# A change to a kernel

A Trainium2 kernel in Tile. Each change is traced through the code before it is run; then its result is given, and at the end why.

## The reference

~~~python
import math
import jax, jax.numpy as jnp
from jax import lax
import numpy as np
D_MODEL = 1024
BATCH = 1
SEQ = 512
DEPTH = 2
HEAD_DIM = 64
A_GROUPS = ((128, 1), (512, 4), (2048, 16))
A_HEADS_PER_GROUP = 4
A_HEADS = A_HEADS_PER_GROUP * len(A_GROUPS)
A_WIDTH = A_HEADS * HEAD_DIM
B_HEADS = D_MODEL // HEAD_DIM
B_WIDTH = B_HEADS * HEAD_DIM
N_A = DEPTH // 2
N_B = DEPTH - N_A
D_FF = 2816
CONV_W = 3
ROPE_DIM = HEAD_DIM // 4
ROPE_THETA = 500000.0
BLK = 128
EPS = 1e-6
NEG = -1e30
kernel_name = "yoco_dilated_fox_convffn_trunk"
def rms_norm(x, g):
    x32 = x.astype(jnp.float32)
    y = x32 * lax.rsqrt(jnp.mean(x32 * x32, axis=-1, keepdims=True) + EPS)
    return (y * g.astype(jnp.float32)).astype(x.dtype)
def rope_tables(T):
    pos = jnp.arange(T, dtype=jnp.float32)
    inv = ROPE_THETA ** (-jnp.arange(0, ROPE_DIM, 2, dtype=jnp.float32) / ROPE_DIM)
    ang = pos[:, None] * inv[None, :]
    return jnp.cos(ang), jnp.sin(ang)
def apply_rope(t, cos, sin):
    half = ROPE_DIM // 2
    c = cos[None, :, None, :].astype(t.dtype)
    s = sin[None, :, None, :].astype(t.dtype)
    x1 = t[..., :half]
    x2 = t[..., half:ROPE_DIM]
    return jnp.concatenate([x1 * c - x2 * s, x2 * c + x1 * s, t[..., ROPE_DIM:]], axis=-1)
def banded_attention(q, k, v, n_back):
    N, L, H, D = q.shape
    nb = L // BLK
    qb = q.reshape(N, nb, BLK, H, D)
    kb = k.reshape(N, nb, BLK, H, D)
    vb = v.reshape(N, nb, BLK, H, D)
    def with_prev(t):
        prev = jnp.pad(t[:, :-1], ((0, 0), (1, 0), (0, 0), (0, 0), (0, 0)))
        return jnp.concatenate([prev, t], axis=2)
    kc, vc = with_prev(kb), with_prev(vb)
    s = jnp.einsum('nbqhd,nbkhd->nbhqk', qb, kc).astype(jnp.float32) * (D ** -0.5)
    rel = (jnp.arange(BLK)[:, None] + BLK) - jnp.arange(2 * BLK)[None, :]
    band = (rel >= 0) & (rel <= n_back)
    has_prev = (jnp.arange(nb)[:, None, None] > 0) | (jnp.arange(2 * BLK)[None, None, :] >= BLK)
    mask = band[None] & has_prev
    s = jnp.where(mask[None, :, None], s, NEG)
    m = jnp.max(s, axis=-1, keepdims=True)
    p = jnp.exp(s - m)
    l = jnp.sum(p, axis=-1, keepdims=True)
    o = jnp.einsum('nbhqk,nbkhd->nbqhd', (p / l).astype(v.dtype), vc)
    lse = (m + jnp.log(l))[..., 0]
    return o.reshape(N, L, H, D), lse.transpose(0, 1, 3, 2).reshape(N, L, H)
def dilated_mixer(xn, w_qkv, w_o, cos, sin):
    B, T, _ = xn.shape
    qkv = xn @ w_qkv
    q, k, v = jnp.split(qkv, 3, axis=-1)
    q = apply_rope(q.reshape(B, T, A_HEADS, HEAD_DIM), cos, sin)
    k = apply_rope(k.reshape(B, T, A_HEADS, HEAD_DIM), cos, sin)
    v = v.reshape(B, T, A_HEADS, HEAD_DIM)
    G = A_HEADS_PER_GROUP
    outs, lses = [], []
    for g, (window, r) in enumerate(A_GROUPS):
        L = T // r
        Lp = -(-L // BLK) * BLK
        def gather(t):
            t = t[:, :, g * G:(g + 1) * G].reshape(B, L, r, G, HEAD_DIM)
            t = t.transpose(0, 2, 1, 3, 4).reshape(B * r, L, G, HEAD_DIM)
            return jnp.pad(t, ((0, 0), (0, Lp - L), (0, 0), (0, 0)))
        o, lse = banded_attention(gather(q), gather(k), gather(v), window // r)
        o = o[:, :L].reshape(B, r, L, G, HEAD_DIM).transpose(0, 2, 1, 3, 4).reshape(B, T, G, HEAD_DIM)
        lse = lse[:, :L].reshape(B, r, L, G).transpose(0, 2, 1, 3).reshape(B, T, G)
        outs.append(o)
        lses.append(lse)
    alpha = jax.nn.softmax(jnp.stack(lses, axis=0), axis=0)
    o = jnp.concatenate([outs[g] * alpha[g][..., None].astype(outs[g].dtype)
                         for g in range(len(A_GROUPS))], axis=2)
    return o.reshape(B, T, A_WIDTH) @ w_o
def fox_mixer(xn, w_q, w_o, k, v, c):
    B, T, _ = xn.shape
    q = (xn @ w_q).reshape(B, T, B_HEADS, HEAD_DIM)
    c_t = c.transpose(0, 2, 1)
    scale = HEAD_DIM ** -0.5
    outs = []
    for i in range(T // BLK):
        q0, q1 = i * BLK, (i + 1) * BLK
        s = jnp.einsum('bqhd,bkhd->bhqk', q[:, q0:q1], k[:, :q1]).astype(jnp.float32) * scale
        s = s + (c_t[:, :, q0:q1, None] - c_t[:, :, None, :q1])
        causal = jnp.arange(q0, q1)[:, None] >= jnp.arange(q1)[None, :]
        s = jnp.where(causal, s, NEG)
        p = jax.nn.softmax(s, axis=-1).astype(v.dtype)
        outs.append(jnp.einsum('bhqk,bkhd->bqhd', p, v[:, :q1]))
    o = jnp.concatenate(outs, axis=1)
    return o.reshape(B, T, B_WIDTH) @ w_o
def conv_ffn(xn, w_up, cw, cb, w_down):
    a = xn @ w_up
    T = a.shape[1]
    ap = jnp.pad(a, ((0, 0), (CONV_W - 1, 0), (0, 0)))
    a = sum(ap[:, j:j + T] * cw[j] for j in range(CONV_W)) + cb
    gate, val = jnp.split(a, 2, axis=-1)
    return (jax.nn.gelu(gate, approximate=True) * val) @ w_down
def setup_inputs(seed: int = 0) -> dict:
    key = jax.random.key(seed)
    ks = jax.random.split(key, 14)
    def nrm(k, shape, fan_in):
        return jax.random.normal(k, shape, jnp.float32) * fan_in ** -0.5
    return {
        "x": jax.random.normal(ks[0], (BATCH, SEQ, D_MODEL), jnp.float32),
        "norm_gains": 1.0 + 0.05 * jax.random.normal(ks[1], (DEPTH, 4, D_MODEL), jnp.float32),
        "w_qkv_a": nrm(ks[2], (N_A, D_MODEL, 3 * A_WIDTH), D_MODEL),
        "w_o_a": nrm(ks[3], (N_A, A_WIDTH, D_MODEL), A_WIDTH),
        "w_q_b": nrm(ks[4], (N_B, D_MODEL, B_WIDTH), D_MODEL),
        "w_o_b": nrm(ks[5], (N_B, B_WIDTH, D_MODEL), B_WIDTH),
        "kv_norm": 1.0 + 0.05 * jax.random.normal(ks[6], (D_MODEL,), jnp.float32),
        "w_kvf": nrm(ks[7], (D_MODEL, 2 * B_WIDTH + B_HEADS), D_MODEL),
        "b_f": 3.0 + 0.5 * jax.random.normal(ks[8], (B_HEADS,), jnp.float32),
        "w_up": nrm(ks[9], (DEPTH, D_MODEL, 2 * D_FF), D_MODEL),
        "conv_w": nrm(ks[10], (DEPTH, CONV_W, 2 * D_FF), CONV_W),
        "conv_b": 0.01 * jax.random.normal(ks[11], (DEPTH, 2 * D_FF), jnp.float32),
        "w_down": nrm(ks[12], (DEPTH, D_FF, D_MODEL), D_FF),
    }
def reference(x, norm_gains, w_qkv_a, w_o_a, w_q_b, w_o_b, kv_norm, w_kvf, b_f,
              w_up, conv_w, conv_b, w_down):
    B, T, _ = x.shape
    cos, sin = rope_tables(T)
    h = x
    k_sh = v_sh = c_sh = None
    for l in range(DEPTH):
        g = norm_gains[l]
        if l < N_A:
            mix = dilated_mixer(rms_norm(h, g[0]), w_qkv_a[l], w_o_a[l], cos, sin)
        else:
            if l == N_A:
                kvf = rms_norm(h, kv_norm) @ w_kvf
                k_sh = kvf[..., :B_WIDTH].reshape(B, T, B_HEADS, HEAD_DIM)
                v_sh = kvf[..., B_WIDTH:2 * B_WIDTH].reshape(B, T, B_HEADS, HEAD_DIM)
                log_f = jax.nn.log_sigmoid((kvf[..., 2 * B_WIDTH:] + b_f).astype(jnp.float32))
                c_sh = jnp.cumsum(log_f, axis=1)
            j = l - N_A
            mix = fox_mixer(rms_norm(h, g[0]), w_q_b[j], w_o_b[j], k_sh, v_sh, c_sh)
        h = h + rms_norm(mix, g[1])
        f = conv_ffn(rms_norm(h, g[2]), w_up[l], conv_w[l], conv_b[l], w_down[l])
        h = h + rms_norm(f, g[3])
    return h
_drawn_inputs = setup_inputs
def setup_inputs(seed=0):
    import zlib
    import numpy as np
    out = dict(_drawn_inputs(seed))
    spreads = {}
    factors = {'conv_b': 4.734}
    for name, (base, spread) in spreads.items():
        noise = np.random.default_rng([zlib.crc32(name.encode()), seed]).standard_normal(out[name].shape)
        drawn = base * np.exp(spread * noise) if base else spread * noise
        out[name] = __import__('jax').numpy.asarray(drawn.astype(out[name].dtype))
    for name, factor in factors.items():
        out[name] = (out[name] * factor).astype(out[name].dtype)
    return out
~~~

## The kernel

This version passes the check below. Parts that the changes do not touch are left out, as marked.

~~~python
from contextlib import ExitStack
import concourse.bass as bass
import concourse.tile as tile
from concourse import mybir
from concourse.masks import make_identity
from concourse._compat import with_exitstack
F32 = mybir.dt.float32
F32R = mybir.dt.float32r
BF16 = mybir.dt.bfloat16
AF = mybir.ActivationFunctionType
ALU = mybir.AluOpType
D = 1024
# ... lines 13 to 71 left out
def trunk_kernel(ctx, tc, x, norm_gains, w_qkv_a, w_o_a, w_q_b, w_o_b, kv_norm, w_kvf, b_f,
                 w_up, conv_w, conv_b, w_down, rope, out):
    nc = tc.nc
    act, dve, pool, pe, sp = nc.scalar, nc.vector, nc.gpsimd, nc.tensor, nc.sync
# ... lines 76 to 151 left out
    def load_x(b):
        sp.dma_start(h[:, b, :], xv[b * 128:(b + 1) * 128, :])
    def load_gain(src, name):
        t = t4([128, D], name=name)
        sp.dma_start(t, bass.AP(tensor=src.tensor, offset=src.offset, ap=[[0, 128], [1, D]]))
# ... lines 157 to 160 left out
    sp.dma_start(g_row, norm_gains[0:1, 0, :])
# ... lines 162 to 176 left out
    sp.dma_start(rp, rope)
# ... lines 178 to 384 left out
    class Final:
# ... lines 386 to 389 left out
        def out(self, b):
            self.mix.add(b, H2, lambda s: sp.dma_start(outv[b * 128:(b + 1) * 128, s], h[:, b, s]))
# ... lines 392 to 413 left out
    def load_conv(l):
        rows = t2([44, 4, 128], name="cv_rows")
        for j in range(3):
            sp.dma_start(rows[:, j, :], conv_w[l, j].rearrange("(c p) -> c p", p=128))
        sp.dma_start(rows[:, 3, :], conv_b[l].rearrange("(c p) -> c p", p=128))
# ... lines 419 to 426 left out
    def down_sums(pairs, place, queue, lag, behind):
        live, n = [], len(pairs)
        for i in range(n + lag + behind):
            if i < n:
                l, j = pairs[i]
                a, b = place()
                live.append((a, b))
                r = w_down[l][j * 256:j * 256 + 256, :].rearrange("(c p) d -> c p d", p=128)
                sp.dma_start(a, r[0])
                sp.dma_start(b[:, 0:512], r[1, :, 512:1024])
                sp.dma_start(b[:, 512:1024], r[1, :, 0:512])
            if 0 <= i - lag < n:
                a, b = live[i - lag]
                dve.tensor_tensor(a[:, 0:512], a[:, 512:1024], a[:, 0:512], ALU.subtract)
                dve.tensor_tensor(a[:, 512:1024], b[:, 0:512], a[:, 512:1024], ALU.subtract)
                dve.tensor_tensor(b[:, 0:512], b[:, 0:512], a[:, 0:512], ALU.subtract)
                dve.tensor_tensor(b[:, 512:1024], b[:, 512:1024], b[:, 0:512], ALU.subtract)
            i -= lag + behind
            if i >= 0:
                l, j = pairs[i]
                for q, t in enumerate(live[i]):
                    queue.dma_start(dT[l][j, :, q * 1024:q * 1024 + 1024], t)
            yield
    def in_one():
# ... lines 451 to 454 left out
    def ffn(l, bd, cp, nxt, ahead):
# ... lines 456 to 546 left out
        def pair_load(j):
            if j < ND:
                acts[j] = k = t8([128, 1024], name="dact")
                sp.dma_start(k[:, 0:512], hD[2 * j])
                sp.dma_start(k[:, s2_], hD[2 * j + 1, :, 256:512])
# ... lines 552 to 566 left out
        def load_two(j):
            if j < ND:
                later2[j] = k, r4 = t4([128, 768], name="dact2"), t2([128, 512], name="dt4")
                sp.dma_start(k[:, 0:256], sD[j])
                sp.dma_start(k[:, 256:768], hD[2 * j + 1])
                sp.dma_start(r4, dT[l][j, :, 1536:2048])
# ... lines 573 to 701 left out
        before = None
        for c in range(2, NF):
            if c == NF - 4:
                pair_load(0)
            if c == NF - 3:
                sums = down_sums([(l, ND - 2), (l, ND - 1)], in_one, pool, 1, 0)
                next(sums)
            steps = weights(c + 2) if c + 2 < NF else iter(())
            banks = [bank([128, T], name="up") for _ in range(2)]
            if c in SEVEN:
# ... lines 712 to 724 left out
                next(steps)
# ... lines 726 to 731 left out
                next(steps)
                next(steps, None)
# ... lines 734 to 737 left out
                next(steps, None)
                dve.tensor_tensor(o3, o3, s12, ALU.add)
                next(steps, None)
                dve.tensor_tensor(o2, o2, s1, ALU.add)
            else:
                for s in range(2):
# ... lines 744 to 749 left out
                    if c == NF - 2:
                        next(sums)
# ... lines 752 to 756 left out
                    next(steps, None)
                    next(extra, None)
# ... lines 759 to 853 left out
    def stat_out():
        sp.dma_start(sd.rearrange("(b p) c -> p b c", p=128), st0)
    def stat_in():
        sp.dma_start(st[:, 0], sd.rearrange("(l r) c -> l r c", r=4))
# ... lines 858 to 910 left out
        ws = [[t.rearrange("p (k c) -> p k c", k=4) for t in W.get()] for _ in range(2)]
        for b in range(4):
            if b % 2 == 0:
                banks.append(bank([128, 2, 256], name="v_ps"))
            for kc in range(KD):
                wh, wl = ws[kc // 4]
                ah, al = ax(0, b, kc)
                mm3(banks[b // 2][:, b % 2, :], ah, al, wh[:, kc % 4, :], wl[:, kc % 4, :],
                    kc == 0, kc == KD - 1)
            if b == 1:
                V[0] = t4([128, 4, 256], name="V0")
            if b % 2:
                act.copy(V[0][:, b - 1:b + 1, :], banks[b // 2])
                for f in between[b // 2]:
                    f()
    def later(f, *a):
        return lambda: f(*a)
    L = later
    W.ahead = 1
    ws, qk_banks = {}, {}
    def norm0(b):
        xn[b] = normed(b, rstd_h(b), gain0)
    def transpose0(b):
        transpose_in(b, xn.pop(b), xT)
    def qk0(b, *pieces):
        if b not in qk_banks:
            qk_banks[b] = bank([128, T], name="qk_ps")
        for s in pieces:
            if s not in ws:
                ws[s] = [t.rearrange("p (k c) -> p k c", k=2) for t in W.get()]
            wh, wl = ws[s]
            for k in range(2):
                kc = 2 * s + k
                ah, al = ax(0, b, kc)
                mm3(qk_banks[b], ah, al, wh[:, k, :], wl[:, k, :], kc == 0, kc == KD - 1)
    norm0(0)
    W.split(1)
    transpose0(0)
    W.split(2)
    qk0(0, 0)
    norm0(1)
    qk0(0, 1)
    W.split(3)
    transpose0(1)
    qk0(0, 2)
    norm0(2)
    qk0(1, 0)
    W.split(4)
    qk0(1, 1, 2)
    transpose0(2)
    qk0(0, 3)
    norm0(3)
    qk0(1, 3)
    qk_post(0, 0, qk_banks[0])
    qk_post(0, 1, qk_banks[1])
    reorder(0, 1)
    qk0(2, 0, 1)
    transpose0(3)
    qk0(2, 2, 3)
    W.split(5)
    qk_post(0, 2, qk_banks[2])
    sums = down_sums([(1, 6), (1, 7), (1, 8)], in_two, sp, 2, 2)
    next(sums)
    qk0(3, 0, 1, 2, 3)
    W.ahead = 4
    W.split(6)
    qk_post(0, 3, qk_banks[3])
    next(sums)
    reorder(2, 3)
    def wide_proj(g, name, post, between):
        banks = [bank([128, T], name=name) for _ in range(4)]
        for s in range(4):
            w = W.get()
            wh, wl = (t.rearrange("p (k c) -> p k c", k=2) for t in w)
            for b in range(4):
                for k in range(2):
                    kc = 2 * s + k
                    ah, al = ax(g, b, kc)
                    mm3(banks[b], ah, al, wh[:, k, :], wl[:, k, :], kc == 0, kc == KD - 1)
                if s == 3:
# ... lines 991 to 1005 stand in the diff
        [L(p_transpose, 0, 0)],
        [L(scores, 0, 2), L(scores, 0, 3), L(p_transpose, 0, 1), L(next, sums)],
        [L(p_transpose, 0, 2), L(next, sums)],
        [stat_out, L(p_transpose, 0, 3), L(next, sums)]])
    wide_proj(2, "qk_ps", qk_post, [
        [L(qk_transpose, 1, 0), L(qk_transpose, 1, 1), L(next, sums)],
        [L(qk_transpose, 1, 2), L(scores, 1, 0), L(scores, 1, 1)],
        [L(qk_transpose, 1, 3), L(p_transpose, 1, 0)],
        [L(scores, 1, 2), L(scores, 1, 3), L(p_transpose, 1, 1), stat_in]])
    wide_proj(1, "v_ps", v_post, [
        [L(qk_transpose, 2, 0), L(qk_transpose, 2, 1), L(p_transpose, 1, 2)],
        [L(qk_transpose, 2, 2), L(qk_transpose, 2, 3), L(scores, 2, 0), L(scores, 2, 1), L(p_transpose, 1, 3)],
        [L(scores, 2, 2), L(scores, 2, 3), L(p_transpose, 2, 0)],
        [factors, L(p_transpose, 2, 1), L(p_transpose, 2, 2), L(p_transpose, 2, 3)]])
    for g in range(2):
        for pr in range(2):
            pv(g, pr)
    weigh(0, 0)
    weigh(0, 1)
    combine(0, 0)
    pv(2, 0)
    pv(2, 1)
    weigh(1, 0)
    combine(0, 1)
    weigh(1, 1)
    combine(1, 0)
    weigh(2, 0)
    combine(1, 1)
    weigh(2, 1)
    rows = load_conv(0)
    grow = t2([16, 128], name="g_rows")
    sp.dma_start(grow[0:8, :], kv_norm.rearrange("(k p) -> k p", p=128))
    sp.dma_start(grow[8:16, :], norm_gains[1, 0].rearrange("(k p) -> k p", p=128))
    gcol = sml.tile([128, 16], F32, tag="gcol", name="gcol", bufs=1)
    cp = []
    def late():
        combine(2, 0)
        combine(2, 1)
        cp.append(conv_columns(rows))
        pg = bank([128, 16], name="g_ps")
        pe.transpose(pg, grow, ident[:16, :16])
        dve.tensor_copy(gcol, pg)
    bd = Boundary(load_gain(norm_gains[0, 1], "gain01"), load_gain(norm_gains[0, 2], "gain02"), "xb")
    Proj(6, 4, lambda kc: (OT[kc // 2][:, 0, kc % 2, :], OT[kc // 2][:, 1, kc % 2, :])).finish(bd, 4, late)
    bd2 = SharedBoundary(load_gain(norm_gains[0, 3], "gain03"), gcol, "xk")
    ffn(0, bd, cp[0], bd2, 4)
    wf = t2([128, 8, 16], name="wf")
    sp.dma_start(wf, w_kvf[:, 2048:2064].rearrange("(k p) c -> p k c", p=128))
    wfh = sml.tile([128, 8, 16], F32R, tag="wfh", name="wfh", bufs=1)
    wfl = sml.tile([128, 8, 16], F32R, tag="wfl", name="wfl", bufs=1)
    dve.tensor_copy(wfh, wf)
    dve.tensor_tensor(wfl, wf, wfh.bitcast(F32), ALU.subtract)
    bfc = sml.tile([16, 1], F32, tag="bfc", name="bfc", bufs=1)
    sp.dma_start(bfc, b_f.rearrange("(p o) -> p o", o=1))
    kst = {}
    def halves(hh):
        own = slice(64 * hh, 64 * hh + 64)
        return own, slice(64 - 64 * hh, 128 - 64 * hh)
    def keys(c):
        o = bank([128, T], name="k_ps")
        feat_mm(W.get(), bd2.xT, o, ALL)
        if c % 2 == 0:
            kst[c // 2] = t8([128, 4, T], F32R, name=f"kst{c // 2}")
        ts = [kst[(2 * c + hh) // 4][:, (2 * c + hh) % 4, :] for hh in range(2)]
        for hh in range(2):
            own, _ = halves(hh)
            act.copy(ts[hh][own], o[own])
        for hh in range(2):
            own, other = halves(hh)
            dve.tensor_tensor(ts[hh][other], o[own], ts[hh][own].bitcast(F32), ALU.subtract)
    Vt = {}
    def values(banks, w, s, blocks):
        for b in blocks:
            for k in range(2):
                kc = 2 * s + k
                ah, al = xs(bd2.xT, kc, slice(b * 128, b * 128 + 128))
                mm3(banks[b], ah, al, w[0][:, k, :], w[1][:, k, :], kc == 0, kc == KD - 1)
    def value_weight():
        return [t.rearrange("p (k c) -> p k c", k=2) for t in W.get()]
    def keep_values(hf, b, o):
# ... lines 1086 to 1088 left out
    down1 = down_sums([(1, j) for j in range(6)], in_two, pool, 1, 0)
# ... lines 1090 to 1111 left out
    next(down1)
    cks = {}
    def load_ck(j):
        t = t4([128, 2, T], name="ck")
        s = cd[2 * j:2 * j + 2, :]
        sp.dma_start(t, bass.AP(tensor=s.tensor, offset=s.offset, ap=[[0, 128], [T, 2], [1, T]]))
# ... lines 1118 to 1179 left out
    for c in range(8):
# ... lines 1181 to 1186 left out
        if 1 <= c <= 5:
            next(gate)
        if c in (0, 1):
            next(down1)
        if c == 6:
            sp.dma_start(cd, c8)
# ... lines 1193 to 1198 left out
    for s in range(4):
        values(banks, value_weight(), s, range(4))
        next(down1, None)
# ... lines 1202 to 1373 left out
~~~

## The check

Each version is built for the chip and then run in the instruction-level simulator with its race detector on. The run must end, and the outputs must be finite and agree with the reference within bounds. A version can fail by a data race, a semaphore race, a deadlock, NaN or inf, wrong values, a read of memory that it has not written, or a refusal by the build. The simulator fills memory that was never written with NaN and refuses most reads of bytes that still belong to an earlier tile. Tile gives a tile its slot at its first write; tiles of one tag take their slots in the order in which the code first writes them, while other ready work may be reordered; a deadlock over slots is found when the kernel is built. The race detector takes semaphore waits and drains, with what follows from them, as order. Queue order serves between TensorE's matmuls and transposes, except in the row-tile case below; on another engine it does not order a compute instruction's write after an earlier compute instruction's read, whatever the distance. It also counts as data races, when nothing orders them, two engines on one PSUM bank and 32-partition quadrant, reads included; two matmuls from different row tiles of one tiling mode into one bank and quadrant; and two Pool instructions in which different Q7 cores both read or both write the same 16 partitions, the cores being counted from each operand's start partition. A wait on an engine's compute instruction covers its earlier compute instructions. Most reads of SBUF or PSUM bytes last written under another tensor's name are refused, padding included.

## Change 1, to the kernel above

~~~diff
--- before.py
+++ after.py
@@ -991,15 +991,14 @@
                     post(g, b, banks[b])
             for f in between[s]:
                 f()
-            if (g, name) != (1, "qk_ps") or s >= 1:
-                next(down0, None)
+            next(down0, None)
     def v_post(g, b, o):
         if b == 0:
             for i in (1, 2):
                 V[i] = t4([128, 4, 256], name=f"V{i}")
         act.copy(V[1][:, b, :], o[:, 0:256])
         dve.tensor_copy(V[2][:, b, :], o[:, 256:512])
-    down0 = down_sums([(0, j) for j in range(9)], in_one, sp, 1, 1)
+    down0 = down_sums([(0, j) for j in range(9)], in_one, sp, 1, 2)
     v_proj0([[L(qk_transpose, 0, 0), L(qk_transpose, 0, 1)],
              [L(qk_transpose, 0, 2), L(qk_transpose, 0, 3), L(scores, 0, 0), L(scores, 0, 1), L(next, sums)]])
     wide_proj(1, "qk_ps", qk_post, [
~~~

### Trace

1. The diff, in order.
   - Hunk a: in `wide_proj`, the guard `(g, name) != (1, "qk_ps") or s >= 1` goes. `next(down0, None)` now also runs after step s = 0 of the first wide projection. It touches the tiles of `in_one`, the SP queue and `dT[0]`.
   - Hunk b: `down0` gets `behind` 2 instead of 1. The store of pair j moves one generator step back relative to its load. Same tiles, same queue, nine pairs.

2. Does the generator still finish? `for i in range(n + lag + behind)` was 9+1+1 = 11 passes and is now 9+1+2 = 12. The printed calls are `wide_proj(1, "qk_ps")`, `wide_proj(2, "qk_ps")` and `wide_proj(1, "v_ps")`, four steps each. That was 12-1 = 11 calls and is now 12. Number them 0 to 11. The counts agree.

3. By hand, first trips. Call 0: i=0, `place()`, three loads of pair 0; `0 <= -1` is false; i becomes -3, no store. Call 1: load 1, subtractions on pair 0, i=-2. Call 2: load 2, sums 1, i=-1. Call 3: load 3, sums 2, `i -= 3` gives 0, store of pair 0.
   Middle, call 7: load 7, sums 6, store 4.
   End: call 8 loads 8, sums 7, stores 5. Call 9 has `i < n` false, sums 8, stores 6. Calls 10 and 11 store 7 and 8. Each pair is loaded, summed and stored once, and pair 8 is stored before call 11 reaches its `yield`.

4. Is `dT[0]` fully written before `ffn(0, ...)` reads it? Pairs 0 to 8 come from `down0`. The last two come from `down_sums([(l, ND - 2), (l, ND - 1)], in_one, pool, 1, 0)`, untouched. The last `wide_proj` ends before `ffn` in code order, so the recorded dependency makes the reads in `load_two` wait for the store's completion semaphore. Old store steps: pair j at old pass j+2, which was call number j+3 on the new numbering. The new one is also j+3. The stores stay where they were; only loads and sums move one call earlier.

5. Is `down0` bound at the new first call? `down0 = down_sums(...)` stands above `v_proj0` and the first `wide_proj`. `v_proj0` does not advance it. The default None is irrelevant. No name error.

6. Can sums and stores use the wrong data? `live[i - lag]` and, after the decrement, `live[i]` index by pair; at call 3 `live` has four entries and index 0 is pair 0. The four subtractions keep their order and operands on SBUF; their in-place hazards are tracked as before. A pair now has the whole of call j+2 between sum and store, and nothing writes it there.

7. Slots. Peak live pairs in code order: at call 3, pairs 0, 1, 2 and 3, against three before. Suppose the tag behind `in_one` has only three slots: can load 3 wait for ever? It needs pair 0's release, which needs store 0. Store 0 depends on sums 0, which depend on load 0, by data none of them on load 3. In the written order store 0 comes behind load 3 on the same SP queue, so it can be scheduled ahead of the blocked load only if that order is not fixed. A later pair never feeds an earlier one, so by data the pairs alone form no cycle.

8. Could pair 0, placed one step earlier, stand before another tile of its tag whose write is needed to free the slot? The moved position is after `p_transpose(0, 0)` and before the second step's `scores` and `p_transpose(0, 1)`. Those bodies, `in_one` and the pool's buffer counts are left out. Pairs 1 to 8 likewise move one step ahead of other tiles. If every slot were held by tiles waiting for a later first write in the tag, the build would find a deadlock. No printed line shows such holding.

9. Space: the diff changes no `bufs`, shape or tag, so nothing grows.

10. Other generator: `sums` has 3+2+2 = 7 passes. Its calls are two direct, one in `v_proj0`, three in the first `wide_proj` and one in the second, 7 in all. `L(next, sums)` never overruns, and the change does not touch it. Its destinations are `dT[1]`, disjoint from `dT[0]`.

11. Weighing. The two hunks fit together: one more call, one more pass. The riskiest access is the load of pair 3 before the store of pair 0. It is closed if the tag has slots enough, or if `queue.dma_start(dT[l][j, ...], t)`, which by data depends only on that pair's own sums, can be issued ahead of that load. What remains is the unseen slot count of step 7 and the unseen slot order of step 8. The forecast is a pass, with a slot deadlock as the likeliest alternative.

Verdict before the run: it passes the check (chance of passing: 84 in 100).

### Result

The version passed the check.

## Why change 1 passed

A near version produced NaN or inf:

~~~text
NonfiniteError: dT0_75 has 65536 nan elements, 100%
~~~

From that version to this one:

~~~diff
--- before.py
+++ after.py
@@ -992,6 +992,5 @@
             for f in between[s]:
                 f()
-            if (g, name) != (1, "qk_ps") or s >= 1:
-                next(down0, None)
+            next(down0, None)
     def v_post(g, b, o):
         if b == 0:
~~~

`down_sums` makes `n + lag + behind` passes. With nine pairs, lag 1 and behind 2 that is 12, and the store of pair 8 comes only in the last pass, when `i -= lag + behind` gives 8. The printed calls are `wide_proj(1, "qk_ps", ...)`, `wide_proj(2, "qk_ps", ...)` and `wide_proj(1, "v_ps", ...)`, four steps each. With the unconditional `next(down0, None)` they advance the generator 12 times, so `queue.dma_start(dT[l][j, :, q * 1024:q * 1024 + 1024], t)` is issued for every pair 0 to 8. This rule comes from the code.

The near version differs only in the guard `(g, name) != (1, "qk_ps") or s >= 1`, which skips one call. Eleven calls leave pass 12 unrun, so pair 8's row of `dT[0]` is never written. The default `None` hides nothing there, for the generator is simply abandoned. The message reports `dT0_75` as 65536 NaN, 100%. That is 128 by 512, the size of a 512-column read of `dT[l][j]`, likely of pair 8. The fill of unwritten memory with NaN is the simulator's.

The passing kernel before the change kept the guard, and was protected by behind 1: 11 passes for 11 calls.

On a chip. No chip run of this version is shown, and a pass in the simulator leaves that open.

The trace in hindsight. The forecast was right. Step 2 decided it by matching 12 passes to 12 calls, and step 3 confirmed that pair 8's store falls in the last call. The recount agrees: loads at call j, sums at j+1, stores at j+3, four live pairs at the peak against three before, and seven calls for the seven passes of `sums`. Step 8 rested on left-out lines, the bodies of `in_one` and the pool's buffer counts. The result settles its doubt: the build found no slot deadlock with loads one call earlier and stores unmoved. It also settles step 4's reliance on the tracked order between stores and later reads in the simulator.

To carry over. When the lag of a generator that is advanced by hand changes, count its passes against every call that advances it, since `next(..., None)` gives no error when the last stores are left unissued.
